# Branch-merge stage of the trunk: scratch buffers for the gated products, with the waits and instruction order around them

A Trainium2 kernel in raw Bass, reviewed for correctness before it was run.

## The reference

~~~python
import jax, jax.numpy as jnp
from jax import lax
import numpy as np
D_MODEL = 1024
BATCH = 1
SEQ = 512
DEPTH = 2
CHUNK = 64
HEAD_DIM = 64
A_Q_HEADS = 8
A_KV_HEADS = 2
A_WINDOW_CHUNKS = 1
B_CHANNELS = 512
B_CONV = 3
C_HEADS = 8
C_BACK_CHUNKS = 8
C_REL_MAX = 256
C_REL_SIZE = CHUNK + C_REL_MAX
D_FF = 2816
FFN_CONV = 3
ROPE_THETA = 10000.0
EPS = 1e-6
NEG_INF = -1e30
N_BRANCHES = 3
A_Q = A_Q_HEADS * HEAD_DIM
A_KV = A_KV_HEADS * HEAD_DIM
C_W = C_HEADS * HEAD_DIM
SPLIT_SIZES = (A_Q, A_KV, A_KV, B_CHANNELS, B_CHANNELS, B_CHANNELS, C_W, C_W, C_W, N_BRANCHES * D_MODEL)
IN_COLS = A_Q + 2 * A_KV + 3 * B_CHANNELS + 3 * C_W + N_BRANCHES * D_MODEL
kernel_name = "chunk_causal_hybrid_gated_trunk"
def rmsnorm(x, g):
    xf = x.astype(jnp.float32)
    y = xf * lax.rsqrt(jnp.mean(xf * xf, axis=-1, keepdims=True) + EPS)
    return (y * g.astype(jnp.float32)).astype(x.dtype)
def rope(t, pos):
    half = HEAD_DIM // 2
    inv = ROPE_THETA ** (-jnp.arange(half, dtype=jnp.float32) / half)
    ang = pos.astype(jnp.float32)[:, None] * inv[None, :]
    cos = jnp.cos(ang)[None, :, None, :]
    sin = jnp.sin(ang)[None, :, None, :]
    tf = t.astype(jnp.float32)
    t1, t2 = tf[..., :half], tf[..., half:]
    out = jnp.concatenate([t1 * cos - t2 * sin, t2 * cos + t1 * sin], axis=-1)
    return out.astype(t.dtype)
def causal_dwconv(x, w):
    k_w = w.shape[0]
    s = x.shape[1]
    xp = jnp.pad(x, ((0, 0), (k_w - 1, 0), (0, 0)))
    out = xp[:, 0:s] * w[0]
    for k in range(1, k_w):
        out = out + xp[:, k:k + s] * w[k]
    return out
def chunk_band(t, n_back):
    b, s = t.shape[0], t.shape[1]
    nc = s // CHUNK
    tc = t.reshape((b, nc, CHUNK) + t.shape[2:])
    tp = jnp.pad(tc, [(0, 0), (n_back, 0)] + [(0, 0)] * (tc.ndim - 2))
    band = jnp.stack([tp[:, j:j + nc] for j in range(n_back + 1)], axis=2)
    return band.reshape((b, nc, (n_back + 1) * CHUNK) + t.shape[2:])
def band_valid(nc, n_back):
    ci = jnp.arange(nc)[:, None] - n_back + jnp.arange(n_back + 1)[None, :]
    return jnp.repeat(ci >= 0, CHUNK, axis=1)
def window_gqa_sinks(q, k, v, sinks):
    b, s = q.shape[0], q.shape[1]
    nc = s // CHUNK
    grp = A_Q_HEADS // A_KV_HEADS
    qc = q.reshape(b, nc, CHUNK, A_KV_HEADS, grp, HEAD_DIM)
    kb = chunk_band(k, A_WINDOW_CHUNKS)
    vb = chunk_band(v, A_WINDOW_CHUNKS)
    scores = jnp.einsum('bcqkgd,bcskd->bckgqs', qc, kb).astype(jnp.float32) * (HEAD_DIM ** -0.5)
    valid = band_valid(nc, A_WINDOW_CHUNKS)[None, :, None, None, None, :]
    scores = jnp.where(valid, scores, NEG_INF)
    sink = jnp.broadcast_to(sinks.astype(jnp.float32).reshape(1, 1, A_KV_HEADS, grp, 1, 1),
                            scores.shape[:-1] + (1,))
    p = jax.nn.softmax(jnp.concatenate([scores, sink], axis=-1), axis=-1)[..., :-1]
    out = jnp.einsum('bckgqs,bcskd->bcqkgd', p.astype(v.dtype), vb)
    return out.reshape(b, s, A_Q)
def chunk_relbias_attention(q, k, v, rel_table):
    b, s = q.shape[0], q.shape[1]
    nc = s // CHUNK
    band = (C_BACK_CHUNKS + 1) * CHUNK
    qc = q.reshape(b, nc, CHUNK, C_HEADS, HEAD_DIM)
    kb = chunk_band(k, C_BACK_CHUNKS)
    vb = chunk_band(v, C_BACK_CHUNKS)
    scores = jnp.einsum('bcqhd,bcshd->bchqs', qc, kb).astype(jnp.float32) * (HEAD_DIM ** -0.5)
    q_local = jnp.arange(CHUNK)
    k_off = jnp.arange(band) - C_BACK_CHUNKS * CHUNK
    rel = jnp.clip(q_local[:, None] - k_off[None, :], -(CHUNK - 1), C_REL_MAX) + (CHUNK - 1)
    bias = rel_table.astype(jnp.float32)[:, rel]
    valid = band_valid(nc, C_BACK_CHUNKS)[None, :, None, None, :]
    scores = jnp.where(valid, scores + bias[None, None], NEG_INF)
    p = jax.nn.softmax(scores, axis=-1)
    out = jnp.einsum('bchqs,bcshd->bcqhd', p.astype(v.dtype), vb)
    return out.reshape(b, s, C_W)
def setup_inputs(seed: int = 0) -> dict:
    key = jax.random.key(seed)
    ks = jax.random.split(key, 16)
    f32 = jnp.float32
    def nrm(k, shape, scale):
        return jax.random.normal(k, shape, f32) * scale
    return {
        "x": nrm(ks[0], (BATCH, SEQ, D_MODEL), 1.0),
        "mix_norm_g": 1.0 + nrm(ks[1], (DEPTH, D_MODEL), 0.05),
        "w_in": nrm(ks[2], (DEPTH, D_MODEL, IN_COLS), D_MODEL ** -0.5),
        "attn_sinks": nrm(ks[3], (DEPTH, A_Q_HEADS), 1.0),
        "conv_b_w": nrm(ks[4], (DEPTH, B_CONV, B_CHANNELS), B_CONV ** -0.5),
        "rel_bias": nrm(ks[5], (DEPTH, C_HEADS, C_REL_SIZE), 0.2),
        "w_o_a": nrm(ks[6], (DEPTH, A_Q, D_MODEL), A_Q ** -0.5),
        "w_o_b": nrm(ks[7], (DEPTH, B_CHANNELS, D_MODEL), B_CHANNELS ** -0.5),
        "w_o_c": nrm(ks[8], (DEPTH, C_W, D_MODEL), C_W ** -0.5),
        "w_out": nrm(ks[9], (DEPTH, D_MODEL, D_MODEL), D_MODEL ** -0.5),
        "ffn_norm_g": 1.0 + nrm(ks[10], (DEPTH, D_MODEL), 0.05),
        "w_up": nrm(ks[11], (DEPTH, D_MODEL, 2 * D_FF), D_MODEL ** -0.5),
        "ffn_conv_w": nrm(ks[12], (DEPTH, FFN_CONV, 2 * D_FF), FFN_CONV ** -0.5),
        "w_down": nrm(ks[13], (DEPTH, D_FF, D_MODEL), D_FF ** -0.5),
        "final_norm_g": 1.0 + nrm(ks[14], (D_MODEL,), 0.05),
    }
def reference(x, mix_norm_g, w_in, attn_sinks, conv_b_w, rel_bias, w_o_a, w_o_b, w_o_c,
              w_out, ffn_norm_g, w_up, ffn_conv_w, w_down, final_norm_g):
    b, s, d = x.shape
    pos = jnp.arange(s, dtype=jnp.int32)
    split_idx = np.cumsum(SPLIT_SIZES)[:-1].tolist()
    for l in range(DEPTH):
        h = rmsnorm(x, mix_norm_g[l])
        proj = h @ w_in[l]
        qa, ka, va, bg, cg, ub, qc, kc, vc, gl = jnp.split(proj, split_idx, axis=-1)
        qa = rope(qa.reshape(b, s, A_Q_HEADS, HEAD_DIM), pos)
        ka = rope(ka.reshape(b, s, A_KV_HEADS, HEAD_DIM), pos)
        va = va.reshape(b, s, A_KV_HEADS, HEAD_DIM)
        ya = window_gqa_sinks(qa, ka, va, attn_sinks[l]) @ w_o_a[l]
        yb = (bg * causal_dwconv(cg * ub, conv_b_w[l])) @ w_o_b[l]
        qc = qc.reshape(b, s, C_HEADS, HEAD_DIM)
        kc = kc.reshape(b, s, C_HEADS, HEAD_DIM)
        vc = vc.reshape(b, s, C_HEADS, HEAD_DIM)
        yc = chunk_relbias_attention(qc, kc, vc, rel_bias[l]) @ w_o_c[l]
        gates = jax.nn.sigmoid(gl.astype(jnp.float32)).astype(x.dtype).reshape(b, s, N_BRANCHES, d)
        mixed = gates[:, :, 0] * ya + gates[:, :, 1] * yb + gates[:, :, 2] * yc
        x = x + mixed @ w_out[l]
        h = rmsnorm(x, ffn_norm_g[l])
        up = causal_dwconv(h @ w_up[l], ffn_conv_w[l])
        gate, val = jnp.split(up, 2, axis=-1)
        x = x + (jax.nn.silu(gate) * val) @ w_down[l]
    return rmsnorm(x, final_norm_g)
_drawn_inputs = setup_inputs
def setup_inputs(seed=0):
    import zlib
    import numpy as np
    out = dict(_drawn_inputs(seed))
    spreads = {}
    factors = {'attn_sinks': 8.0, 'rel_bias': 3.185}
    for name, (base, spread) in spreads.items():
        noise = np.random.default_rng([zlib.crc32(name.encode()), seed]).standard_normal(out[name].shape)
        drawn = base * np.exp(spread * noise) if base else spread * noise
        out[name] = __import__('jax').numpy.asarray(drawn.astype(out[name].dtype))
    for name, factor in factors.items():
        out[name] = (out[name] * factor).astype(out[name].dtype)
    return out
~~~

## The kernel before

This version failed with a data race:

~~~text
RaceCondition: Single-core race (core 0)
WRITE(tmp4) without proper synchronization with prior op READ(tmp4) which is DVE instruction #302, but this WRITE is only synchronized with DVE instructions through #301.
Prior Instruction I-7162 : DVE TensorTensor wait:S[evac]>=R[DVE_tmp_7159] out=[dt.float32@merged_53_set:[[4096, 128], [1, 512]]] in=[dt.float32@merged_53_set:[[4096, 128], [1, 512]], dt.float32@tmp4_set+2:[[514, 128], [1, 512]]] op=AluOpType.add  update:S[merged_sum]++1
Current Instruction I-7166 : DVE TensorScalarPtr wait:S[gate_ready]>=R[DVE_tmp_7163] out=[dt.float32@tmp4_set+2:[[514, 128], [1, 512]]] in=[dt.float32@tmp3_set+2:[[514, 128], [1, 512]], 1, dt.float32@psum_set+512:[[4096, 128], [1, 512]]] op0=AluOpType.add reverse0=False op1=AluOpType.mult reverse1=False apply_transpose=False is_tensor_scalar_addr=False is_scalar_tensor_tensor=True is_tensor_tensor_scan=False negate_second_output=False  update:S[evac]++1
~~~

Parts that the change does not touch are left out, as marked.

~~~python
from contextlib import ExitStack
import numpy as np
import concourse.bass as bass
from concourse import mybir
F32 = mybir.dt.float32
F32R = mybir.dt.float32r
ALU = mybir.AluOpType
ACT = mybir.ActivationFunctionType
P = 128
D_MODEL = 1024
SEQ = 512
DEPTH = 2
CHUNK = 64
HEAD_DIM = 64
A_Q_HEADS = 8
A_KV_HEADS = 2
B_CHANNELS = 512
C_HEADS = 8
C_REL_MAX = 256
C_REL_SIZE = CHUNK + C_REL_MAX
D_FF = 2816
TAPS = 3
ROPE_THETA = 10000.0
EPS = 1e-6
MASKED = -1e30
NO_MAX_YET = 3e38
KT = D_MODEL // P
TT = SEQ // P
HALF = P // 2
PAIRS = 4
FF_T = D_FF // P
SCALE = HEAD_DIM ** -0.5
TILES = 8
U_A = 0
U_C = U_A + 6
U_B = U_C + 12
U_MERGE = U_B + 12
U_OUT = U_MERGE + 36
U_UP = U_OUT + KT
U_DOWN = U_UP + 2 * FF_T
UNITS = U_DOWN + FF_T * KT // TILES
assert UNITS % 4 == 0 and U_UP % 2 == 0 and (U_UP + 4) % 4 == (U_UP % 4)
RAW_SLOTS, HI_SLOTS, LO_SLOTS = 4, 4, 2
PROJ_BANKS = 3
SCORE_BANK, PT_BANK, O_BANK = 3, 5, 7
MS_BANK, RB_BANK = 5, 6
O_OUT = U_MERGE + 3 * 2 * KT
O_UP = O_OUT + KT
O_DOWN = O_UP + 2 * FF_T
OUTS = O_DOWN + KT
A_START = U_C + 1
C_START = U_MERGE + 14
PG2, PGN, PCB, PCF = 0, KT, 2 * KT, 2 * KT + 4 * TAPS
PSK = PCF + 2 * FF_T * TAPS
NPAR = PSK + A_Q_HEADS
REL_EXT = 2 * SEQ
# ... lines 57 to 61 left out
def merge_group(u):
    g, part = divmod(u - U_MERGE, 3)
    return g // 4, g % 4, part
def unit_outs(u):
    if u < U_MERGE:
        return [u]
    g, part = divmod(u - U_MERGE, 3)
    first = U_MERGE + 4 * g
    return [[first], [first + 1], [first + 2, first + 3]][part]
def head_at(slot):
    for off, start in ((0, A_START), (8, C_START)):
        h = slot - start
        if 0 <= h < 8 + 2:
            return off, (h if h < 8 else None), (h - 1 if 0 <= h - 1 < 8 else None), (h - 2 if 0 <= h - 2 < 8 else None)
    return None
def item(off, h, t):
    return (off + h) * TT + t
def key_tiles(off, t):
    return list(range(max(t - 1, 0), t + 1)) if off == 0 else list(range(t + 1))
def build_trunk(nc, xT, weights, g_first, params, rope, rel, outT):
    ctx = ExitStack()
    with ctx:
        def sb(name, shape, dt=F32):
            return ctx.enter_context(nc.sbuf_tensor(name, shape, dt))
        def sem(name):
            return ctx.enter_context(nc.semaphore(name))
        rel_ext_dram = nc.dram_tensor("rel_ext_dram", [DEPTH * C_HEADS, REL_EXT], F32, kind="Internal").ap()
        x = sb("x", [P, KT, SEQ])
        xg_hi = sb("xg_hi", [P, KT, SEQ], F32R)
        xg_lo = sb("xg_lo", [P, KT, SEQ], F32R)
        rnorm = sb("rnorm", [P, SEQ])
        sq_sum = sb("sq_sum", [P, SEQ])
        raw = sb("raw", [P, RAW_SLOTS, TILES * P])
        w_hi = sb("w_hi", [P, HI_SLOTS, TILES * P], F32R)
        w_lo = sb("w_lo", [P, LO_SLOTS, TILES * P], F32R)
        par_all = sb("par_all", [P, DEPTH, NPAR])
        par = sb("par", [P, NPAR])
        g0 = sb("g0", [P, KT])
        neg_sink = sb("neg_sink", [P, A_Q_HEADS])
        ident = sb("ident", [P, P])
        ones = sb("ones", [P, 1])
        minus_half = sb("minus_half", [P, TT])
        ms = sb("ms", [P, TT])
        r_tok = sb("r_tok", [P, TT])
        mask_a = sb("mask_a", [P, 2 * P])
        neg_max = sb("neg_max", [P, 16 * TT])
        denom = sb("denom", [P, 16 * TT])
        sink_e = sb("sink_e", [P, 8 * TT])
        tmp = [sb(f"tmp{i}", [P, SEQ + 2]) for i in range(5)]
        sb("zone", [P, 44 * SEQ])
        zone_at = nc.sbuf_base - 4 * 44 * SEQ
        sb("soft", [P, 1280 + TT * SEQ])
        soft_at = nc.sbuf_base - 4 * (1280 + TT * SEQ)
        def view(name, base, start, shape, dt=F32):
            return nc.alloc_sbuf_tensor_at(name, [P] + shape, dt, offset=base + 4 * start)
        T = SEQ
        qa = view("qa", zone_at, 0, [PAIRS, T])
        ka = view("ka", zone_at, 4 * T, [T])
        va = view("va", zone_at, 5 * T, [TT, P])
        rope_sb = view("rope_sb", zone_at, 6 * T, [2, T])
        merged = view("merged", zone_at, 0, [KT, T])
        qc = view("qc", zone_at, 8 * T, [PAIRS, T])
        kc = view("kc", zone_at, 12 * T, [PAIRS, T])
        vc = view("vc", zone_at, 16 * T, [TT, T])
        bias = view("bias", zone_at, 20 * T, [C_HEADS, T])
        mix_hi = view("mix_hi", zone_at, 8 * T, [KT, T], F32R)
        mix_lo = view("mix_lo", zone_at, 16 * T, [KT, T], F32R)
        ya_hi = view("ya_hi", zone_at, 28 * T, [PAIRS, T], F32R)
        ya_lo = view("ya_lo", zone_at, 32 * T, [PAIRS, T], F32R)
        ybc_hi = view("ybc_hi", zone_at, 36 * T, [PAIRS, T], F32R)
        ybc_lo = view("ybc_lo", zone_at, 40 * T, [PAIRS, T], F32R)
        ff_hi = view("ff_hi", zone_at, 0, [FF_T, T], F32R)
        ff_lo = view("ff_lo", zone_at, FF_T * T, [FF_T, T], F32R)
        prob = [view(f"prob{t}", soft_at, 64 * t * (t + 1), [(t + 1) * P]) for t in range(TT)]
        prob_t = view("prob_t", soft_at, 1280, [TT, T])
        wide = [view(f"wide{i}", soft_at, T * i, [T]) for i in range(6)]
        x_out = view("x_out", zone_at, 0, [KT, T])
        rel_tab = view("rel_tab", soft_at, 0, [C_REL_SIZE])
        rel_ext = view("rel_ext", soft_at, T, [REL_EXT])
        psum = ctx.enter_context(nc.psum_tensor("psum", [P, 8, SEQ], F32))
        raw_in = [sem(f"raw_in{i}") for i in range(RAW_SLOTS)]
        x_in = [sem(f"x_in{i}") for i in range(4)]
        g_in, par_in, rope_in, rel_in, bias_in = (sem(n) for n in ("g_in", "par_in", "rope_in", "rel_in", "bias_in"))
        rel_built, rel_stored, out_stored = sem("rel_built"), sem("rel_stored"), sem("out_stored")
        ident_set, consts_set, bias_masked, scores_seen = sem("ident_set"), sem("consts_set"), sem("bias_masked"), sem("scores_seen")
        zeros_set = sem("zeros_set")
        unit_steps = Tally(sem("unit_steps"), 2 * UNITS, 2 * HI_SLOTS)
        scores_done = Tally(sem("scores_done"), 16 * TT)
# ... lines 150 to 168 left out
        ff_act = Tally(sem("ff_act"), 4 * FF_T)
        evac = Tally(sem("evac"), OUTS, 1)
        xlo_ready = Tally(sem("xlo_ready"), 2 * KT)
        sum_step = Tally(sem("sum_step"), 2 * (KT - 1))
# ... lines 173 to 182 left out
        o_lo_ready = Tally(sem("o_lo_ready"), 8)
        merged_sum = Tally(sem("merged_sum"), 2 * KT)
        mix_lo_ready = Tally(sem("mix_lo_ready"), KT)
        ff_vec = Tally(sem("ff_vec"), 7 * FF_T)
# ... lines 187 to 197 left out
        def _(sp):
# ... lines 199 to 208 left out
            def load_bias(l):
                sp.wait_ge(rel_stored, 16)
                rows = bass.AP(tensor=rel_ext_dram.tensor, offset=0,
                               ap=[[C_HEADS * REL_EXT, DEPTH], [1, P], [REL_EXT, C_HEADS], [1, SEQ]])
                sp.dma_start(bias[:], rows[bass.ds(l, 1)].rearrange("a p h n -> (a p) h n")).then_inc(bias_in, 16)
            with sp.Fori(0, DEPTH) as l:
# ... lines 215 to 257 left out
        def _(act):
# ... lines 259 to 262 left out
            def split_x(l, norm, k, gain):
                nc.scalar.activation(xg_hi[:, k, :], x[:, k, :], ACT.Identity, scale=gain).then_inc(xhi_ready.sem, 1)
                dst = sq_sum[:] if k == 0 else tmp[k % 2][:, 2:]
                nc.scalar.activation(dst, x[:, k, :], ACT.Square).then_inc(sq_ready.sem, 1)
            def row_factor_out(l, norm):
                wait(act, rb_done, l, norm)
                nc.scalar.copy(rnorm[:], psum[:, RB_BANK, :]).then_inc(rnorm_ready.sem, 1)
            def rotate(l, u):
                wait(act, evac, l, u)
                for q in range(4):
                    r = nc.scalar.copy(wide[2 + u % 2][32 * q:32 * q + 32, :],
                                       wide[u % 2][32 * (q ^ 1):32 * (q ^ 1) + 32, :])
                r.then_inc(rot_done.sem, 1)
            def softmax_stage(l, slot):
# ... lines 277 to 280 left out
                if h_v is not None and h_v % 2:
                    pair = (off + h_v) // 2
                    hi = ya_hi if off == 0 else ybc_hi
                    wait(act, pv_done, l, off + h_v)
                    nc.scalar.copy(hi[:, h_v // 2, :], psum[:, O_BANK, :]).then_inc(o_hi_ready.sem, 1)
# ... lines 286 to 316 left out
            with act.Fori(0, DEPTH) as l:
                for u in range(HI_SLOTS):
                    hi_part(l, u, u)
                for u in range(U_OUT):
# ... lines 321 to 323 left out
                    if u < 5:
                        rotate(l, u)
                    if u == U_C + 0 or U_C + 9 <= u < U_C + 13:
                        m = 0 if u == U_C else u - (U_C + 9) + 1
                        wait(act, vt_done, l, m)
                        if m == 0:
                            nc.scalar.copy(va[:], psum[:, PT_BANK, :].rearrange("p (t f) -> p t f", f=P)
                                           ).then_inc(v_ready.sem, 1)
                        else:
                            nc.scalar.copy(vc[:, :, (m - 1) * P:m * P],
                                           psum[:, SCORE_BANK + m % 2, :].rearrange("p (t f) -> p t f", f=P)
                                           ).then_inc(v_ready.sem, 1)
                    if U_B <= u < U_MERGE:
                        c, part = divmod(u - U_B, 3)
                        if part == 1:
                            wait(act, convb, l, 5 * c)
                            nc.scalar.activation(wide[2 + c % 2][:], tmp[c % 2][:, 2:], ACT.Identity,
                                                 scale=par[:, PCB + 3 * c + 2:PCB + 3 * c + 3]
                                                 ).then_inc(tapb_done.sem, 1)
                        if part == 2:
                            wait(act, convb, l, 5 * c + 3)
                            nc.scalar.copy(ybc_hi[:, c, :], wide[2 + c % 2][:]).then_inc(yb_hi_ready.sem, 1)
                    if U_MERGE <= u < U_OUT:
                        br, mp, part = merge_group(u)
                        if part < 2:
                            wait(act, evac, l, unit_outs(u)[0])
                            nc.scalar.activation(tmp[2 + part][:, 2:], tmp[part][:, 2:], ACT.Tanh, scale=0.5
                                                 ).then_inc(gate_ready.sem, 1)
                        elif br == 2:
                            for m in (2 * mp, 2 * mp + 1):
                                wait(act, merged_sum, l, KT + m)
                                nc.scalar.activation(mix_hi[:, m, :], merged[:, m, :], ACT.Identity, scale=0.5
                                                     ).then_inc(mix_hi_ready.sem, 1)
                    softmax_stage(l, u + 1)
                for k in range(KT):
                    hi_part(l, U_OUT + HI_SLOTS + k, (U_OUT + k) % 4)
                    wait(act, evac, l, O_OUT + k)
                    split_x(l, 1, k, par[:, PG2 + k:PG2 + k + 1])
                def up_pair(i, b, first=False):
                    for j in range(2):
                        hi_part(l, U_UP + HI_SLOTS + 2 * b + j + i * 4, (U_UP + 2 * b + j) % 4)
                        if first and j == 0:
                            row_factor_out(l, 1)
                        wait(act, evac, l, O_UP + 2 * b + j + i * 4)
                        nc.scalar.activation(wide[2 * b + j][:], tmp[2 * b + j][:, 2:], ACT.Identity,
                                             scale=par[:, bass.ds(i * 6 + (PCF + 3 * (FF_T * j + b) + 2), 1)]
                                             ).then_inc(ff_act.sem, 1)
# ... lines 371 to 373 left out
                    nc.scalar.copy(ff_hi[:, bass.ds(i * 2 + b, 1), :].rearrange("p a t -> p (a t)"), wide[4 + b][:]
                                   ).then_inc(ff_act.sem, 1)
                up_pair(0, 0, first=True)
                up_pair(0, 1)
                with act.Fori(1, FF_T // 2) as i:
                    up_pair(i, 0)
                    up_pair(i, 1)
                for u in range(U_DOWN, UNITS):
                    if u + HI_SLOTS < UNITS:
                        hi_part(l, u + HI_SLOTS, u % 4)
                    for k in range(KT):
                        if (k * FF_T + FF_T - 1) // TILES == u - U_DOWN:
                            wait(act, evac, l, O_DOWN + k)
                            split_x(l + 1, 0, k, par[:, PGN + k:PGN + k + 1])
            row_factor_out(DEPTH, 0)
        @block.tensor
        def _(pe):
# ... lines 391 to 393 left out
            def weight_unit(l, u, slot, lo_slot, tiles, before=None, gap=None):
                wait(pe, hi_ready, l, u)
                for i, (dst, a_hi, a_lo, first, _) in enumerate(tiles):
                    if gap and i in (0, 3, 6):
                        gap(i // 3)
                    if before:
                        before(i)
                    w = w_hi[:, slot, i * P:(i + 1) * P]
                    nc.tensor.matmul(dst, w, a_hi, start=first, stop=False)
                    m = nc.tensor.matmul(dst, w, a_lo, start=False, stop=False)
                m.then_inc(unit_steps.sem, 1)
                if gap:
                    gap(3)
                wait(pe, lo_ready, l, u)
                for i, (dst, a_hi, _, _, last) in enumerate(tiles):
                    m = nc.tensor.matmul(dst, w_lo[:, lo_slot, i * P:(i + 1) * P], a_hi, start=False, stop=last)
                m.then_inc(unit_steps.sem, 1)
            def x_tiles(bank):
# ... lines 412 to 417 left out
            def sum_squares(l, norm):
                wait(pe, sum_step, l, (norm + 1) * (KT - 1) - 1)
                wait(pe, sq_ready, l, norm * KT)
                for t in range(TT):
                    m = nc.tensor.matmul(psum[:, MS_BANK, t:t + 1], sq_sum[:, t * P:(t + 1) * P], ones[:],
                                         start=True, stop=True)
                m.then_inc(sumsq_done.sem, 1)
            def spread_row_factors(l, norm):
                wait(pe, rtok_ready, l, norm)
                for t in range(TT):
                    m = nc.tensor.matmul(psum[:, RB_BANK, t * P:(t + 1) * P],
                                         r_tok[:, t:t + 1].to_broadcast([P, P]), ident[:], start=True, stop=True)
                m.then_inc(rb_done.sem, 1)
            def scores(l, off, h, t):
                n, kts = item(off, h, t), key_tiles(off, t)
                j, at = h // 2, HALF * (h % 2)
                q = (qa if off == 0 else qc)[at:at + HALF, j, t * P:(t + 1) * P]
                keys = slice(kts[0] * P, (kts[-1] + 1) * P)
                k = ka[at:at + HALF, keys] if off == 0 else kc[at:at + HALF, j, keys]
                if h == 0 and t == 0:
                    if off == 0:
                        wait(pe, qk_ready, l, 4)
                    else:
                        wait(pe, v_ready, l, 4)
                if t >= 2 or h > 0:
                    wait(pe, logits_ready, l, n - 2)
                m = nc.tensor.matmul(psum[:, SCORE_BANK + n % 2, 0:len(kts) * P], q, k, start=True, stop=True)
                m.then_inc(scores_done.sem, 1)
            def transpose_probs(l, off, h, t):
                n, kts = item(off, h, t), key_tiles(off, t)
                wait(pe, prob_ready, l, n)
                if n == 0:
                    wait(pe, v_ready, l, 0)
                if t >= 2 or h > 0:
                    wait(pe, probt_ready, l, n - 2)
                for b in range(len(kts)):
# ... lines 454 to 456 left out
            def weighted_values(l, off, h):
                at = HALF * (h % 2)
                wait(pe, probt_ready, l, item(off, h, TT - 1))
                if h % 2 == 0 and (off or h):
                    wait(pe, o_lo_ready, l, (off + h) // 2 - 1)
                if off == 0:
                    for t in range(TT):
                        kts = key_tiles(off, t)
                        for kt in kts:
                            m = nc.tensor.matmul(psum[at:at + HALF, O_BANK, t * P:(t + 1) * P],
                                                 va[:, kt, at:at + HALF], prob_t[:, kt, t * P:(t + 1) * P],
                                                 start=(kt == kts[0]), stop=(kt == kts[-1]))
                else:
                    for kt in range(TT):
                        m = nc.tensor.matmul(psum[at:at + HALF, O_BANK, kt * P:],
# ... lines 472 to 474 left out
            def transpose_values(l, m, u):
                wait(pe, evac, l, u)
                bank = PT_BANK if m == 0 else SCORE_BANK + m % 2
                if m >= 3:
                    wait(pe, v_ready, l, m - 2)
                for t in range(TT):
                    r = nc.tensor.transpose(psum[:, bank, t * P:(t + 1) * P], tmp[u % 2][:, 2 + t * P:2 + (t + 1) * P],
                                            ident[:])
                r.then_inc(vt_done.sem, 1)
# ... lines 484 to 501 left out
            with pe.Fori(0, DEPTH) as l:
                for u in range(U_OUT):
                    outs = unit_outs(u)
                    for o in outs:
                        pe.wait_ge(evac.sem, evac.after(l, max(o - PROJ_BANKS, -1)))
                    before = x_waits(l, 0) if u == 0 else None
                    if len(outs) == 1:
                        tiles = x_tiles(outs[0] % PROJ_BANKS)
                    else:
                        br, mp, _ = merge_group(u)
                        y_hi, y_lo = (ya_hi, ya_lo) if br == 1 else (ybc_hi, ybc_lo)
                        tiles = [(psum[:, o % PROJ_BANKS, :], y_hi[:, k, :], y_lo[:, k, :], k == 0, k == 3)
                                 for o in outs for k in range(4)]
                        if mp == 0:
                            if br == 0:
                                wait(pe, yb_hi_ready, l, 3)
                                wait(pe, convb, l, 19)
                            else:
                                wait(pe, o_hi_ready, l, 3 if br == 1 else 7)
                                wait(pe, o_lo_ready, l, 3 if br == 1 else 7)
                    weight_unit(l, u, u % 4, u % 2, tiles, before, lambda gap, u=u: extra(l, u, gap))
                with pe.Fori(0, KT // 4) as i:
                    for j in range(4):
                        u = U_OUT + j
                        pe.wait_ge(evac.sem, evac.after(l, O_OUT + j - 3 + i * 4))
                        tiles = [(psum[:, j, :], mix_hi[:, k, :], mix_lo[:, k, :], k == 0, k == KT - 1)
                                 for k in range(KT)]
                        def mix_waits(k):
                            wait(pe, mix_hi_ready, l, k)
                            wait(pe, mix_lo_ready, l, k)
                        weight_unit(l, i * 4 + u, u % 4, u % 2, tiles, mix_waits if j == 0 else None)
                def up_units(i, first=False):
                    for j in range(4):
                        u = U_UP + j
                        def norm_steps(gap, j=j):
                            if (j, gap) == (0, 3):
                                sum_squares(l, 1)
                            if (j, gap) == (1, 1):
                                spread_row_factors(l, 1)
                        pe.wait_ge(evac.sem, evac.after(l, O_UP + j - 4 + i * 4))
                        weight_unit(l, i * 4 + u, u % 4, u % 2, x_tiles(j),
                                    x_waits(l, 1) if first and j == 0 else None, norm_steps if first else None)
                up_units(0, first=True)
                with pe.Fori(1, FF_T // 2) as i:
                    up_units(i)
                for u in range(U_DOWN, UNITS):
                    tiles = []
                    for i in range(TILES):
                        m, k = divmod((u - U_DOWN) * TILES + i, FF_T)
                        if k == 0 or i == 0:
                            wait(pe, evac, l, O_DOWN + m - 4)
                        tiles.append((psum[:, m % 4, :], ff_hi[:, k, :], ff_lo[:, k, :], k == 0, k == FF_T - 1))
                    def ff_waits(i, u=u):
                        pair = (u - U_DOWN) * TILES + i
                        if pair < FF_T:
                            wait(pe, ff_act, l, 4 * pair + 3)
                            wait(pe, ff_vec, l, 7 * pair + 6)
                    weight_unit(l, u, u % 4, u % 2, tiles, ff_waits)
            sum_squares(DEPTH, 0)
            spread_row_factors(DEPTH, 0)
        @block.vector
        def _(dve):
            dve.sem_inc(evac.sem, evac.credit)
            nc.vector.memset(ones[:], 1.0)
            nc.vector.memset(minus_half[:], -0.5)
            for i in range(5):
                nc.vector.memset(tmp[i][:, 0:2], 0.0)
            for half, masked in ((0, (1, 0, 0, 1)), (1, (1, 1, 0, 0))):
                for chunk in range(4):
                    last = nc.vector.memset(mask_a[HALF * half:HALF * half + HALF, chunk * CHUNK:(chunk + 1) * CHUNK],
                                            MASKED if masked[chunk] else 0.0)
            last.then_inc(consts_set, 1)
            def unit_wait(l, u):
                dve.wait_ge(unit_steps.sem, unit_done(l, u))
            def scaled(dst, bank, factor=1.0):
                return nc.vector.scalar_tensor_tensor(dst, psum[:, bank, :], factor, rnorm[:], ALU.mult, ALU.mult)
            def add_square(l, norm, k, parity):
                wait(dve, sq_ready, l, norm * KT + k)
                nc.vector.tensor_tensor(sq_sum[:], sq_sum[:], tmp[parity][:, 2:], ALU.add).then_inc(sum_step.sem, 1)
            def lo_of_x(l, norm, k, gain):
                wait(dve, xhi_ready, l, norm * KT + k)
                nc.vector.scalar_tensor_tensor(xg_lo[:, k, :], x[:, k, :], gain, xg_hi[:, k, :].bitcast(F32),
                                               ALU.mult, ALU.subtract).then_inc(xlo_ready.sem, 1)
            def mean_square(l, norm):
                wait(dve, sumsq_done, l, norm)
                nc.vector.tensor_scalar(ms[:], psum[:, MS_BANK, 0:TT], 1.0 / D_MODEL, EPS, ALU.mult, ALU.add
                                        ).then_inc(ms_ready.sem, 1)
            def rope_out(l, u):
                dst = qa[:, u, :] if u < 4 else ka[:]
                wait(dve, evac, l, u)
                nc.vector.tensor_tensor(dst, wide[u % 2][:], rope_sb[:, 0, :], ALU.mult).then_inc(rope_mul.sem, 1)
                wait(dve, rot_done, l, u)
                nc.vector.tensor_tensor(wide[2 + u % 2][:], wide[2 + u % 2][:], rope_sb[:, 1, :], ALU.mult
                                        ).then_inc(rope_mul.sem, 1)
                wait(dve, rope_mul, l, 2 * u + 1)
                nc.vector.tensor_tensor(dst, dst, wide[2 + u % 2][:], ALU.add).then_inc(qk_ready.sem, 1)
            def yb_lo(l, c):
                wait(dve, yb_hi_ready, l, c)
                nc.vector.tensor_tensor(ybc_lo[:, c, :], wide[2 + c % 2][:], ybc_hi[:, c, :].bitcast(F32),
                                        ALU.subtract).then_inc(convb.sem, 1)
            def mix_lo_part(l, m):
                wait(dve, mix_hi_ready, l, m)
                nc.vector.scalar_tensor_tensor(mix_lo[:, m, :], merged[:, m, :], 0.5, mix_hi[:, m, :].bitcast(F32),
                                               ALU.mult, ALU.subtract).then_inc(mix_lo_ready.sem, 1)
            def normalise(l, off, h, t):
                n, width = item(off, h, t), len(key_tiles(off, t)) * P
                wait(dve, exp_done, l, n)
                if off == 0:
                    wait(dve, sink_done, l, n)
                    nc.vector.tensor_tensor(denom[:, n:n + 1], denom[:, n:n + 1], sink_e[:, n:n + 1], ALU.add
                                            ).then_inc(denom_done.sem, 1)
                    wait(dve, denom_done, l, n)
# ... lines 614 to 617 left out
            def softmax_stage(l, slot):
# ... lines 619 to 622 left out
                if h_s is not None:
                    for t in range(TT):
                        n, kts = item(off, h_s, t), key_tiles(off, t)
                        width = len(kts) * P
                        if off == 0:
                            head = h_s // 2 + 4 * (h_s % 2)
                            add = mask_a[:, 2 * P - width:]
                            start = neg_sink[:, head:head + 1]
                            if h_s == 0 and t == 0:
                                wait(dve, nsink_ready, l, 0)
                        else:
                            add, start = bias[:, h_s, width - 1::-1], NO_MAX_YET
                        wait(dve, scores_done, l, n)
                        dve.sem_inc(scores_seen, 1)
                        nc.vector.tensor_tensor_reduce(
                            out=prob[t][:, 0:width], in0=psum[:, SCORE_BANK + n % 2, 0:width], in1=add,
                            scale=-1.0, scalar=start, op0=ALU.add, op1=ALU.min,
                            accum_out=neg_max[:, n:n + 1]).then_inc(logits_ready.sem, 1)
                        if t:
                            normalise(l, off, h_s, t - 1)
                    normalise(l, off, h_s, TT - 1)
                if h_v is not None and h_v % 2:
                    hi, lo = (ya_hi, ya_lo) if off == 0 else (ybc_hi, ybc_lo)
                    wait(dve, o_hi_ready, l, (off + h_v) // 2)
                    nc.vector.tensor_tensor(lo[:, h_v // 2, :], psum[:, O_BANK, :],
# ... lines 648 to 665 left out
            with dve.Fori(0, DEPTH) as l:
# ... lines 667 to 672 left out
                for u in range(U_OUT):
                    outs = unit_outs(u)
                    banks = [o % PROJ_BANKS for o in outs]
                    unit_wait(l, u)
                    if u == 0:
                        wait(dve, rnorm_ready, l, 0)
                        dve.wait_ge(rel_stored, 16)
                        dve.wait_ge(rope_in, l * 16 + 16)
                    if u < 5:
                        scaled(wide[u % 2][:], banks[0], SCALE if u < 4 else 1.0).then_inc(evac.sem, 1)
                        if u:
                            rope_out(l, u - 1)
                    elif u == 5:
                        scaled(tmp[u % 2][:, 2:], banks[0]).then_inc(evac.sem, 1)
                        rope_out(l, 4)
                    elif u < U_C + 4:
                        scaled(qc[:, u - U_C, :], banks[0], SCALE).then_inc(evac.sem, 1)
                    elif u < U_C + 8:
                        scaled(kc[:, u - U_C - 4, :], banks[0]).then_inc(evac.sem, 1)
                    elif u < U_B:
                        scaled(tmp[u % 2][:, 2:], banks[0]).then_inc(evac.sem, 1)
                    elif u < U_MERGE:
                        c, part = divmod(u - U_B, 3)
                        y = wide[2 + c % 2]
                        scaled(wide[(0, 1, 4)[part]][:], banks[0]).then_inc(evac.sem, 1)
                        if part == 0 and c:
                            yb_lo(l, c - 1)
                        if part == 1:
                            wait(dve, evac, l, u)
                            nc.vector.tensor_tensor(tmp[c % 2][:, 2:], wide[0][:], wide[1][:], ALU.mult
                                                    ).then_inc(convb.sem, 1)
                        if part == 2:
                            wait(dve, tapb_done, l, c)
                            for tap in (1, 0):
                                nc.vector.scalar_tensor_tensor(
                                    y[:], tmp[c % 2][:, tap:tap + SEQ], par[:, PCB + 3 * c + tap:PCB + 3 * c + tap + 1],
                                    y[:], ALU.mult, ALU.add).then_inc(convb.sem, 1)
                                wait(dve, convb, l, 5 * c + 2 - tap)
                            wait(dve, evac, l, u)
                            nc.vector.tensor_tensor(y[:], y[:], wide[4][:], ALU.mult).then_inc(convb.sem, 1)
                    else:
                        br, mp, part = merge_group(u)
                        if part < 2:
                            scaled(tmp[part][:, 2:], banks[0]).then_inc(evac.sem, 1)
                            if u == U_MERGE:
                                yb_lo(l, 3)
                            if br == 2 and part == 0 and mp:
                                mix_lo_part(l, 2 * mp - 2)
                                mix_lo_part(l, 2 * mp - 1)
                        else:
                            for b, m in enumerate((2 * mp, 2 * mp + 1)):
                                wait(dve, gate_ready, l, br * KT + m)
                                dst = merged[:, m, :] if br == 0 else tmp[4][:, 2:]
                                nc.vector.scalar_tensor_tensor(dst, tmp[2 + b][:, 2:], 1.0, psum[:, banks[b], :],
                                                               ALU.add, ALU.mult).then_inc(evac.sem, 1)
                                if br:
                                    wait(dve, evac, l, outs[b])
                                    nc.vector.tensor_tensor(merged[:, m, :], merged[:, m, :], tmp[4][:, 2:], ALU.add
                                                            ).then_inc(merged_sum.sem, 1)
                            if br == 2 and mp == 3:
                                mix_lo_part(l, 6)
                                mix_lo_part(l, 7)
                    if u == U_MERGE:
                        dve.wait_ge(bias_in, l * 16 + 16)
                        nc.vector.memset(bias[0:HALF, :, 0:CHUNK], MASKED).then_inc(bias_masked, 1)
                        dve.wait_ge(bias_masked, l + 1)
                    softmax_stage(l, u + 1)
                def residual(bank, k):
                    nc.vector.tensor_tensor(x[:, k, :], x[:, k, :], psum[:, bank, :], ALU.add).then_inc(evac.sem, 1)
                for k in range(KT):
                    unit_wait(l, U_OUT + k)
                    residual(k % 4, k)
                    lo_of_x(l, 1, k, par[:, PG2 + k:PG2 + k + 1])
                    if k > 1:
                        wait(dve, sum_step, l, KT - 1 + k - 2)
                    if k:
                        add_square(l, 1, k, k % 2)
                mean_square(l, 1)
                def up_pair(i, b, first=False):
                    g_in_, v_in_, yg, yv, th = tmp[2 * b], tmp[2 * b + 1], wide[2 * b], wide[2 * b + 1], wide[4 + b]
                    for j in range(2):
                        unit_wait(l, i * 4 + (U_UP + 2 * b + j))
                        if first and j == 0:
                            wait(dve, rnorm_ready, l, 1)
                        scaled(tmp[2 * b + j][:, 2:], 2 * b + j).then_inc(evac.sem, 1)
                    for tap in (1, 0):
                        for j, (src, y) in enumerate(((g_in_, yg), (v_in_, yv))):
                            if tap == 1:
                                wait(dve, ff_act, l, 4 * b + j + i * 8)
                                wait(dve, evac, l, O_UP + 2 * b + j + i * 4)
                            else:
                                wait(dve, ff_vec, l, 7 * b + j + i * 14)
                            nc.vector.scalar_tensor_tensor(
                                y[:], src[:, tap:tap + SEQ], par[:, bass.ds(i * 6 + (PCF + 3 * (FF_T * j + b) + tap), 1)],
                                y[:], ALU.mult, ALU.add).then_inc(ff_vec.sem, 1)
                    wait(dve, ff_act, l, 4 * b + 2 + i * 8)
                    wait(dve, ff_vec, l, 7 * b + 3 + i * 14)
                    nc.vector.scalar_tensor_tensor(th[:], th[:], 1.0, yg[:], ALU.add, ALU.mult).then_inc(ff_vec.sem, 1)
                    wait(dve, ff_vec, l, 7 * b + 4 + i * 14)
                    nc.vector.scalar_tensor_tensor(th[:], th[:], 0.5, yv[:], ALU.mult, ALU.mult
# ... lines 773 to 775 left out
                    nc.vector.tensor_tensor(ff_lo[:, at, :].rearrange("p a t -> p (a t)"), th[:],
                                            ff_hi[:, at, :].rearrange("p a t -> p (a t)").bitcast(F32),
                                            ALU.subtract).then_inc(ff_vec.sem, 1)
                up_pair(0, 0, first=True)
                up_pair(0, 1)
                with dve.Fori(1, FF_T // 2) as i:
# ... lines 782 to 830 left out
def _rope_tables():
    half = HEAD_DIM // 2
    inv = np.float32(ROPE_THETA) ** (-np.arange(half, dtype=np.float32) / np.float32(half))
    angle = (np.arange(SEQ, dtype=np.float32)[None, :] * inv[:, None]).astype(np.float32)
    cos, sin = np.cos(angle), np.sin(angle)
    return np.stack([np.tile(cos, (4, 1)), np.concatenate([-sin, sin, -sin, sin])], axis=1).astype(np.float32)
def kernel(**inputs):
# ... lines 838 to 858 left out
    drams = [nc.dram_tensor(name, v.shape, mybir.dt.from_np(v.dtype), kind="ExternalInput").ap()
             for name, v in arrays.items()]
    out = nc.dram_tensor("outT", (D_MODEL, SEQ), F32, kind="ExternalOutput").ap()
# ... lines 862 to 865 left out
~~~

## The change

The merge stage adds three gated branch outputs into `merged`. The fifth scratch tile is dropped, and each gated product of branches 1 and 2 goes into the gate buffer of its own half, `tmp[0]` or `tmp[1]`, which is dead once its tanh has been taken. Both products are issued before either addition, and with the separate buffers the second product no longer overwrites what the first addition is reading. A wait on `merged_sum` keeps the next group's gate evacuation behind the addition that last read that buffer.

~~~diff
--- before.py
+++ after.py
@@ -106,9 +106,9 @@
         mask_a = sb("mask_a", [P, 2 * P])
         neg_max = sb("neg_max", [P, 16 * TT])
         denom = sb("denom", [P, 16 * TT])
         sink_e = sb("sink_e", [P, 8 * TT])
-        tmp = [sb(f"tmp{i}", [P, SEQ + 2]) for i in range(5)]
+        tmp = [sb(f"tmp{i}", [P, SEQ + 2]) for i in range(4)]
         sb("zone", [P, 44 * SEQ])
         zone_at = nc.sbuf_base - 4 * 44 * SEQ
         sb("soft", [P, 1280 + TT * SEQ])
         soft_at = nc.sbuf_base - 4 * (1280 + TT * SEQ)
@@ -563,9 +563,9 @@
         def _(dve):
             dve.sem_inc(evac.sem, evac.credit)
             nc.vector.memset(ones[:], 1.0)
             nc.vector.memset(minus_half[:], -0.5)
-            for i in range(5):
+            for i in range(4):
                 nc.vector.memset(tmp[i][:, 0:2], 0.0)
             for half, masked in ((0, (1, 0, 0, 1)), (1, (1, 1, 0, 0))):
                 for chunk in range(4):
                     last = nc.vector.memset(mask_a[HALF * half:HALF * half + HALF, chunk * CHUNK:(chunk + 1) * CHUNK],
@@ -712,8 +712,10 @@
                             nc.vector.tensor_tensor(y[:], y[:], wide[4][:], ALU.mult).then_inc(convb.sem, 1)
                     else:
                         br, mp, part = merge_group(u)
                         if part < 2:
+                            if br == 2 or (br, mp > 0) == (1, True):
+                                wait(dve, merged_sum, l, (br - 1) * KT + 2 * mp - 2 + part)
                             scaled(tmp[part][:, 2:], banks[0]).then_inc(evac.sem, 1)
                             if u == U_MERGE:
                                 yb_lo(l, 3)
                             if br == 2 and part == 0 and mp:
@@ -721,15 +723,15 @@
                                 mix_lo_part(l, 2 * mp - 1)
                         else:
                             for b, m in enumerate((2 * mp, 2 * mp + 1)):
                                 wait(dve, gate_ready, l, br * KT + m)
-                                dst = merged[:, m, :] if br == 0 else tmp[4][:, 2:]
+                                dst = merged[:, m, :] if br == 0 else tmp[b][:, 2:]
                                 nc.vector.scalar_tensor_tensor(dst, tmp[2 + b][:, 2:], 1.0, psum[:, banks[b], :],
                                                                ALU.add, ALU.mult).then_inc(evac.sem, 1)
-                                if br:
-                                    wait(dve, evac, l, outs[b])
-                                    nc.vector.tensor_tensor(merged[:, m, :], merged[:, m, :], tmp[4][:, 2:], ALU.add
-                                                            ).then_inc(merged_sum.sem, 1)
+                            for b, m in enumerate((2 * mp, 2 * mp + 1) if br else ()):
+                                wait(dve, evac, l, outs[b])
+                                nc.vector.tensor_tensor(merged[:, m, :], merged[:, m, :], tmp[b][:, 2:], ALU.add
+                                                        ).then_inc(merged_sum.sem, 1)
                             if br == 2 and mp == 3:
                                 mix_lo_part(l, 6)
                                 mix_lo_part(l, 7)
                     if u == U_MERGE:
~~~

## The check

The check is the build for the chip, then a run in the instruction-level simulator with its race detector on. The run must end, and the outputs must be finite and agree with the reference within bounds. The ways it can end:

A. it passes
B. a data race: two accesses to the same memory (SBUF, PSUM or DRAM) that nothing orders, a PSUM bank conflict among them
C. a semaphore race: a wait that different increments can meet, or an increment or clear that is not ordered with a wait and can change what the wait sees
D. deadlock or hang: instructions wait on each other for ever, whether the build finds the cycle, the simulator stops, or the run times out
E. NaN or inf turns up in an output or on the way
F. wrong values: finite, but they differ from the reference by more than the check allows
G. a read of memory that was never written or still holds another tile's data, or an access out of bounds
H. the build refuses the kernel: no space, an operand or instruction that the hardware rules do not allow, or a check of the builder such as low-precision accumulation
I. the chip stops the program with an error

## The review, before the run

**Reported race.** The old `tmp4` was rewritten by product b=1 while addition b=0, which reads it, was not known to have finished. The Trainium skill's VectorE page says the drain between Vector instructions is no data fence, so a semaphore is needed. The products now go to `tmp[0]` and `tmp[1]`, so that pair no longer shares memory.

**`tmp[b]`, product over gate.** ACT reads `tmp[part]` for the tanh and increments `gate_ready`. Its index is 2g+part = 8·br+2·mp+part, which equals `br * KT + m`. DVE waits for exactly that before writing `tmp[b]`. The earlier `scaled` write is ordered through evac, ACT and `gate_ready`.

**`tmp[b]`, addition after product.** `wait(dve, evac, l, outs[b])` names the product's own increment. Out numbering is unchanged, because the two products still increment evac in order.

**`tmp[part]`, next gate over the addition's read.** The new wait uses index `(br - 1) * KT + 2 * mp - 2 + part`.
- br=1, mp=1 gives 0 and 1, the additions of group (1,0).
- br=2, mp=0 gives 6 and 7, the additions of group (1,3).
- br=2, mp=3 gives 12 and 13, the additions of group (2,2).
- br=1, mp=0 needs no wait, since branch 0 has no additions.

All these increments precede the wait in DVE program order, so the wait cannot block for ever. The total is 16 per layer, matching `2 * KT`.

**After the last group.** ACT next writes `tmp[1]` and `tmp[0]` in `split_x`. It has waited for `merged_sum` at KT+7 and for evac at `O_OUT + k`. Safe.

**`merged`.** Branch 0 writes are covered by later evac waits. Branch 1 sums are covered by the new waits before branch 2. ACT reads after `merged_sum` KT+m. Safe.

**`tmp[2+b]`.** ACT rewrites it only after the next group's gate evac, which follows both products in DVE order. Safe.

**Layout.** `zone_at` and `soft_at` are derived from `sbuf_base`, so they move consistently. SBUF use falls by one tile. No visible line still names `tmp[4]`. The pads are zeroed for the four tiles that convolutions read.

**Code beyond the old stopping point.** The race stopped the run at branch 1, mp=0, apparently in layer 0. The later code is not shown to be clean by that run.
- Output projection: outs 75, 76, 77 sit in banks 0, 1, 2. PE waits for `O_OUT-3`, `-2`, `-1`, then `O_OUT` for bank 3. Safe.
- `mix_hi` over qc/kc and `mix_lo` over vc/bias: ACT has waited for `pv_done` of the last C head, and DVE for `o_hi_ready`. Safe.
- Squares: ACT's `tmp[k % 2]` at k follows evac `O_OUT+k`, which comes after `add_square(k-2)` on DVE. Safe.
- Norm 1: `sum_squares` runs in gap 3 of the first up unit, before its `lo_ready` wait, and the factors spread in the second unit. No cycle is visible.
- FFN: seven `ff_vec` steps per tile and waits at 7b+j+14i agree; `ff_act` uses 4b+j+8i. `tmp`, `wide` and `th` reuse is ordered by these and by evac.
- Down projection: bank m%4 waits for `O_DOWN+m-4`. A unit that spans two outputs uses different banks.

**Numerics.** (tanh+1)·y, with the 0.5 applied at `mix_hi` and `mix_lo`, gives the sigmoid gate. Branch order and taps match. Using `tmp[b]` changes no arithmetic.

**Least trusted.** The hidden DVE down stage and the hidden SP reloads of `bias` and `rope_sb` in layer 1, whose memory overlaps `ff_hi` and `ff_lo`. They are unchanged, but the previous run had not reached them.

Chances: A 0.64, B 0.15, C 0.03, D 0.05, E 0.02, F 0.06, G 0.02, H 0.02, I 0.01.

Forecast: A.

## The result

The version passed the check.

## Why

**The old fault.** The message fixes its place. The blocked write reads `psum_set+512`, which is bank 1, and `tmp3`, which is `tmp[2 + b]` with b = 1. The prior addition works on `merged` at offset 0, so m = 0 and mp = 0.

Branch 0 does not use `tmp4`. Branch 2 with mp = 0 is g = 8, with second product out 30 + 4·8 + 3 = 65 and bank 65 % 3 = 2. Branch 1 with mp = 0 is g = 4, out 49, bank 1. So the second product of that group rewrote `tmp4` while the first addition was not known to have finished. The layer is not told.

**Product and addition.** `dst = merged[:, m, :] if br == 0 else tmp[b][:, 2:]` gives each half its own memory, so that pair has nothing left to order. The addition still waits with `wait(dve, evac, l, outs[b])` for its own product. Splitting the loop keeps the evac increments in the order of `outs`. The separate buffers remove the reported conflict. With them, additions interleaved as before would not bring it back (by the code, not run).

**Product over the gate.** ACT reads `tmp[part]` for the tanh and then increments `gate_ready`. The index 2g + part equals `br * KT + m`, so the wait before product b covers the read of `tmp[b]`. Had the product gone to `tmp[1 - b]`, the first product could have overwritten `tmp[1]` while ACT still read it (not run).

**Next gate over the addition.** This hazard is new, because the scratch is now also the gate buffer. `wait(dve, merged_sum, l, (br - 1) * KT + 2 * mp - 2 + part)` names the addition that last read `tmp[part]`. It gives 0 and 1 at (1,1), 6 and 7 at (2,0), and 12 and 13 at (2,3).

PE's own wait does not stand in for it. At part 1 of (2,0), out F + 1, PE waits for evac of F − 2, which is the first product of the group before and no addition. Without `+ part` that gate would wait only for 6, and no visible line would order its write of `tmp[1]` after addition 7 (not run).

**No hang from the wait.** Each awaited addition stands earlier in DVE order. There are 2·KT = 16 increments per layer, which matches the Tally.

**The other buffers.**
- `tmp[2 + part]`: ACT rewrites it after evac of the next gate, a count that includes both earlier products.
- `merged`: branch 2 updates it after the waits have reached 7. ACT reads it only after `wait(act, merged_sum, l, KT + m)`.
- `tmp[0]` and `tmp[1]` in `split_x`: ACT has waited for `merged_sum` KT + 7 and for evac of `O_OUT + k`.

**Numbers.** The products and additions compute the same values as before; only the scratch address and the issue order change.

**What is not settled.** No run leaves out one of the new waits. Some may be redundant. During the C heads, DVE also waits for `scores_done`, which depends on earlier `logits_ready`. In branch 2 after mp = 0, `mix_lo_part` waits for `mix_hi_ready` before the part 1 gate. The pass does not say which waits carry the order.

## On a chip

The simulator pass leaves open whether a chip gives the same numbers and raises no error; no run on a chip is shown. The PSUM page of the Trainium skill says two engines in one bank and quadrant at once raise an error and can corrupt data, so the ordering of PE, ACT and DVE there matters on silicon too.

## The review in hindsight

The forecast was right. The deciding step was to treat the reuse of `tmp[part]` as a new hazard and put numbers into `(br - 1) * KT + 2 * mp - 2 + part`, finding at each boundary that the awaited addition was the last reader. It also matched `gate_ready` 2g + part against `br * KT + m`, which closes the write over a buffer that ACT reads.

It placed the earlier stop at branch 1, mp = 0, without working this out. The bank offset and the `merged` offset in the message give the place. The message does not name the layer, but its #302 fits the review's "apparently in layer 0" if that number counts executed instructions, since the visible lines issue more than 302 DVE instructions in a layer.

It did not ask which new waits do any work, though the visible `scores_done` and `mix_hi_ready` waits already cover some trips. That does not affect the verdict. Its least trusted place, the unchanged later stages, turned out clean.

## What to carry to other kernels

When a scratch buffer is folded into one that already has a role, list the old role's readers and the next trip's writer, and find a wait for each. Put the first, boundary and last trips into every new wait index and name the instruction whose increment it awaits. Program order on VectorE is not enough: the Trainium skill's VectorE page measured stale reads between consecutive Vector instructions with no semaphore, and the race detector stopped the earlier version over two instructions of that one engine.
